# A change to a kernel

A Trainium2 kernel in raw Bass. Each change is traced through the code before it is run; then its result is given, and at the end why.

## The inputs

From the reference program:

~~~python
D_MODEL = 1024
BATCH = 1
SEQ = 256
DEPTH = 1
CHUNK = 64
HEAD_DIM = 64
N_RWKV_HEADS = 8
N_FOX_HEADS = 8
D_RWKV = N_RWKV_HEADS * HEAD_DIM
D_FOX = N_FOX_HEADS * HEAD_DIM
D_MIX = D_RWKV + D_FOX
DECAY_LORA = 64
AAA_LORA = 64
GATE_LORA = 128
R_OFF = 0
K_OFF = D_RWKV
V_OFF = 2 * D_RWKV
WD_OFF = 3 * D_RWKV
AD_OFF = WD_OFF + DECAY_LORA
GD_OFF = AD_OFF + AAA_LORA
RWKV_COLS = GD_OFF + GATE_LORA
FOX_COLS = 4 * D_FOX + N_FOX_HEADS
D_IN = RWKV_COLS + FOX_COLS
Q_BLOCK = 128
N_EXPERTS = 32
TOP_K = 4
D_EXPERT = D_MODEL
SWIGLU_ALPHA = 1.702
SWIGLU_LIMIT = 7.0
EXPERT_BLOCK = 256
NORM_EPS = 1e-6
GN_EPS = 64e-5
N_MOD = 6
kernel_name = 'hybrid_rwkv7_fox_moe_adaln_block'
_drawn_inputs = setup_inputs
def setup_inputs(seed: int = 0):
    key = jax.random.key(seed)
    ks = jax.random.split(key, 32)
    f32 = jnp.float32
    L = DEPTH
    nrm = lambda k, shape, s: jax.random.normal(k, shape, f32) * s
    gain = lambda k, shape: 1.0 + 0.05 * jax.random.normal(k, shape, f32)
    return {
        'x': nrm(ks[0], (BATCH, SEQ, D_MODEL), 1.0),
        'c': nrm(ks[1], (BATCH, D_MODEL), 1.0),
        'w_ada': nrm(ks[2], (L, D_MODEL, N_MOD * D_MODEL), D_MODEL ** -0.5),
        'b_ada': nrm(ks[3], (L, N_MOD * D_MODEL), 0.02),
        'norm1_g': gain(ks[4], (L, D_MODEL)),
        'w_in': nrm(ks[5], (L, D_MODEL, D_IN), D_MODEL ** -0.5),
        'mu_shift': jax.random.uniform(ks[6], (L, RWKV_COLS), f32),
        'w0': jax.random.uniform(ks[7], (L, D_RWKV), f32, -6.0, -1.0),
        'w2': nrm(ks[8], (L, DECAY_LORA, D_RWKV), 0.5 * DECAY_LORA ** -0.5),
        'a0': nrm(ks[9], (L, D_RWKV), 0.5),
        'a2': nrm(ks[10], (L, AAA_LORA, D_RWKV), AAA_LORA ** -0.5),
        'g2': nrm(ks[11], (L, GATE_LORA, D_RWKV), GATE_LORA ** -0.5),
        'k_k': 0.85 + nrm(ks[12], (L, D_RWKV), 0.05),
        'k_a': gain(ks[13], (L, D_RWKV)),
        'r_k': nrm(ks[14], (L, N_RWKV_HEADS, HEAD_DIM), 0.1),
        'gn_w': gain(ks[15], (L, D_RWKV)),
        'gn_b': nrm(ks[16], (L, D_RWKV), 0.02),
        'b_f': jax.random.uniform(ks[17], (L, N_FOX_HEADS), f32, 1.0, 5.0),
        'q_norm_g': gain(ks[18], (L, HEAD_DIM)),
        'k_norm_g': gain(ks[19], (L, HEAD_DIM)),
        'o_norm_g': gain(ks[20], (L, HEAD_DIM)),
        'w_out': nrm(ks[21], (L, D_MIX, D_MODEL), D_MIX ** -0.5),
        'norm2_g': gain(ks[22], (L, D_MODEL)),
        'w_router': nrm(ks[23], (L, D_MODEL, N_EXPERTS), D_MODEL ** -0.5),
        'b_router': nrm(ks[24], (L, N_EXPERTS), 0.01),
        'w_gate_up': nrm(ks[25], (L, N_EXPERTS, D_MODEL, 2 * D_EXPERT), D_MODEL ** -0.5),
        'b_gate_up': nrm(ks[26], (L, N_EXPERTS, 2 * D_EXPERT), 0.02),
        'w_down': nrm(ks[27], (L, N_EXPERTS, D_EXPERT, D_MODEL), D_EXPERT ** -0.5),
        'b_down': nrm(ks[28], (L, N_EXPERTS, D_MODEL), 0.02),
        'final_g': gain(ks[29], (D_MODEL,)),
    }
def setup_inputs(seed=0):
    import zlib
    import numpy as np
    out = dict(_drawn_inputs(seed))
    spreads = {}
    factors = {'gn_w': 2.972,
     'gn_b': 4.077,
     'q_norm_g': 4.365,
     'k_norm_g': 4.3,
     'b_router': 3.106,
     'b_gate_up': 6.822,
     'b_down': 8.0}
    for name, (base, spread) in spreads.items():
        noise = np.random.default_rng([zlib.crc32(name.encode()), seed]).standard_normal(out[name].shape)
        drawn = base * np.exp(spread * noise) if base else spread * noise
        out[name] = jnp.asarray(drawn.astype(out[name].dtype))
    for name, factor in factors.items():
        out[name] = (out[name] * factor).astype(out[name].dtype)
    return out
~~~

## The kernel

This version passes the check below. Parts that the changes do not touch are left out, as marked.

~~~python
import concourse.bass as bass
from concourse import mybir
# ... lines 3 to 8 stand in the diff
ALU = mybir.AluOpType
ACT = mybir.ActivationFunctionType
AX = mybir.AxisListType
P = 128
D = 1024
KT = D // P
T = 256
TT = T // P
HD = 64
NH = 8
NF = NH * HD // P
NC = 512
# ... lines 21 to 23 left out
NE = 32
TOPK = 4
CT = 4
CAP = P // CT
NQ = D // CT
MAXB = T // CAP
# ... lines 30 to 37 left out
LEVELS = (1, 2, 4, 8, 16, 32, 64)
BLK = 64
# ... lines 40 to 46 stand in the diff
GN_EPS = 64e-5
EXPM05 = 0.6065306597126334
ALPHA = 1.702
# ... lines 50 to 57 left out
def build(nc, x, c, w_ada, b_ada, norm1_g, w_in, mu_shift, w0, w2, a0, a2, g2, k_k, k_a, r_k, gn_w,
          gn_b, b_f, q_norm_g, k_norm_g, o_norm_g, w_out, norm2_g, w_router, b_router, w_gate_up,
          b_gate_up, w_down, b_down, final_g, out, dbg=None):
    ctx = ExitStack()
    with ctx:
        sems = {}
        def S(name):
            if name not in sems:
# ... lines 66 to 72 stand in the diff
            return nc.alloc_sbuf_tensor_at(name, list(shape), dt, offset=offset), offset + (n + 31) // 32 * 32
        class Region:
            def __init__(self, offset):
                self.at = offset
# ... lines 77 to 81 left out
        ident = both("ident", [P, P])
        items = both("items", [1, NI + 3], I32)
        n_items = both("n_items", [1, 2], I32)
        last_item = both("last_item", [1, NE], I32)
        first_item = both("first_item", [1, NE + 1], I32)
        hback = place("hback", [P, P], F32, both.at)[0]
        pos = both("pos", [P, TT, NE])
        gates = both("gates", [P, TT, NE])
        slots = both("slots", [P, CAP])
        shT = both("shT", [P, 2, CT])
        base = both.at
        SLOT = 4096
        moe = Region(base + 17 * SLOT)
        aT = moe("aT", [P, 4, 2, CAP])
# ... lines 96 to 98 left out
        evy = moe("evy", [P, NQ])
        assert moe.at <= base + 18 * SLOT
        moe = Region(base + 18 * SLOT)
        xT = moe("xT", [P, 2, CT, CAP])
        xg = moe("xg", [P, NQ])
        gatehot = moe("gatehot", [P, TT, CT, CAP])
        gate2q = moe("gate2q", [P, NQ])
        assert moe.at <= base + 19 * SLOT
        evg = place("evg", [P, NC], F32, base + 16 * SLOT + SLOT // 2)[0]
# ... lines 108 to 113 left out
        ones = moe("ones", [P, P])
        hsum = moe("hsum", [P, CAP])
        dn2 = [place(f"dn2_{u}", [P, n], F32, base + at * SLOT)[0] for u, at, n in ((0, 19, 4 * D), (2, 25, 2 * D))]
        def at_slot(n, name, shape, dt=F32, off=0):
            return place(name, shape, dt, base + n * SLOT + off)[0]
# ... lines 119 to 140 left out
        mix_f = at_slot(18, "mix_f", [P, NF, T])
# ... lines 142 to 168 left out
        osq = at_slot(10, "osq", [P, NF, T])
        qkinv = at_slot(11, "qkinv", [P, 2 * T])
        oinv = at_slot(11, "oinv", [P, T], off=2048)
# ... lines 172 to 208 left out
        Z1 = at_slot(3, "Z1", [P, NF, HD])
        ysq = at_slot(22, "ysq", [P, NF, T])
        mix_r = at_slot(23, "mix_r", [P, NF, T])
        yT = at_slot(21, "yT", [P, NF, T])
# ... lines 213 to 248 stand in the diff
        shw = rt("shw", [P, NE])
        rs2 = rt("rs2", [P, 2])
        assert rt.at <= base + 18 * SLOT
        x1q = at_slot(16, "x1q", [P, NC], off=2048)
        gate2 = at_slot(8, "gate2", [P, D])
        yo = at_slot(4, "yo", [P, TT, D])
        yq = at_slot(6, "yq", [P, D])
        ss3 = at_slot(7, "ss3", [P, 4])
        rs3 = at_slot(7, "rs3", [P, 2], off=64)
        mod_d = nc.dram_tensor("mod_rows", [4 * D], F32, kind="Internal").ap()
        cum_d = nc.dram_tensor("cum_rows", [NH * T], F32, kind="Internal").ap()
        bank = [ctx.enter_context(nc.psum_tensor(f"bank{i}", [P, NC], F32)) for i in range(8)]
# ... lines 261 to 331 left out
        fg = last[:, 3 * D:4 * D]
        def pairs(b, at=0):
            return slice(at + b, at + NC, 4)
# ... lines 335 to 342 left out
        def _(sp):
# ... lines 344 to 380 left out
            for n, u in enumerate((0, 2)):
                sp.wait_ge(S("half_used"), n + 1)
                load_dn(sp, 0, u, 0)
            sp.wait_ge(S("mixf_ready"), 3)
            load_gu_half(sp, 1, 3, 1)
# ... lines 386 to 397 stand in the diff
                    load_gu(sp, e + 1, v, p)
# ... lines 399 to 420 left out
            for n in range(2 * TT):
                t, cols = n // 2, slice(n % 2 * NC, (n % 2 + 1) * NC)
# ... lines 423 to 426 left out
        def _(pool):
            made = [0]
            def step(ins):
                made[0] += 1
                ins.then_inc(S("pool_step"), 1)
                pool.wait_ge(S("pool_step"), made[0])
            g = nc.gpsimd
            def keep(t, pattern, base_, mult, op=ALU.is_ge, fill=0.0):
                step(g.affine_select(out=t, in_=t, compare_op=op, fill=fill, base=base_,
                                     pattern=pattern, channel_multiplier=mult))
# ... lines 437 to 455 left out
            g.tensor_tensor(center[:, :], center[:, :], ident[:, :], ALU.add).then_inc(S("consts"), 1)
# ... lines 457 to 469 left out
            g.iota(slots[:, :], pattern=[[1, CAP]], base=1, channel_multiplier=0,
                   allow_small_or_imprecise_dtypes=True).then_inc(S("consts"), 1)
# ... lines 472 to 481 left out
            for part in range(4):
                hs = slice(2 * part, 2 * part + 2)
                mask = causal[:, :].unsqueeze(1).to_broadcast([P, 2, P])
                step(g.tensor_tensor(cumm[:, hs, :], cumb[:, hs, 0:P], mask, ALU.add))
                g.tensor_tensor(cumb[:, hs, P:T], cumb[:, hs, P:T], mask, ALU.add).then_inc(S("tiles_ready"), 1)
                pool.wait_ge(S("tiles_ready"), part + 1)
            pool.wait_ge(S("p_mm"), INT)
# ... lines 489 to 494 stand in the diff
            pool.dma_start(wr[:, :, :], wview(w_router[0])).then_inc(S("late2_in"), 16)
            pool.wait_ge(S("mod_out"), 16)
            for n, t in enumerate((gate1, scale2)):
                row = (0, 2)[n]
                pool.dma_start(t[:, :], mod_d[row * D:(row + 1) * D].partition_broadcast(P))\
                    .then_inc(S("late_in"), 16)
# ... lines 501 to 522 stand in the diff
                e_i = pool.value_load(items[0:1, bass.ds(i + 1, 1)], min_val=0, max_val=NE - 1)
# ... lines 524 to 526 left out
                for t in range(TT):
                    ins = g.tensor_tensor(gatehot[:, t, :, :], onehot[:, t, :].unsqueeze(1).to_broadcast([P, CT, CAP]),
# ... lines 529 to 535 stand in the diff
            with pool.Fori(1, n_it) as i:
                weigh(i)
        @block.scalar
        def _(act_e):
# ... lines 540 to 714 left out
            a.activation(mrows[:, :], bank[0][0:NROWS, :], ACT.Copy).then_inc(S("mrows_ready"), 1)
            act_e.wait_ge(S("mrows_ready"), 1)
            act_e.dma_start(mod_d.rearrange("(r n) -> r n", n=NC), mrows[:, :]).then_inc(S("mod_out"), 16)
# ... lines 718 to 721 left out
            for t in range(2):
                a.activation(osq[:, 2 * t:2 * t + 2, :], bank[2 + t][:, :].rearrange("p (m t) -> p m t", m=2),
                             ACT.Square).then_inc(S("osq"), 1)
            root(oinv, T, 4)
# ... lines 726 to 732 stand in the diff
                a.activation(rs2[:, t:t + 1], ss2[:, t:t + 1], ACT.Sqrt).then_inc(S("rms_ready"), 1)
            def square1(n):
                act_e.wait_ge(S("x1_ready"), n + 1)
                act_e.wait_ge(S("ss_ready"), TT + n)
                a.activation(x1q[:, :], x1[:, n // 2, n % 2 * NC:(n % 2 + 1) * NC], ACT.Square,
                             accum_out=ss2[:, n:n + 1]).then_inc(S("ss_ready"), 1)
# ... lines 739 to 772 stand in the diff
            def take_scat(i):
# ... lines 774 to 776 left out
                a.activation(scat[:, :], bank[3][:, T:2 * T], ACT.Copy).then_inc(S("scat_ready"), 1)
            def sigmoid(i):
                act_e.wait_ge(S("gate_ready"), i + 1)
                a.activation(sig[:, :, :, :], gated[:, :, :, :], ACT.Silu, scale=ALPHA).then_inc(S("sig_ready"), 1)
# ... lines 781 to 785 left out
            def last_slab(e, after):
                act_e.wait_ge(S("dn_mm"), 4 * after)
# ... lines 788 to 795 stand in the diff
                for p in range(2):
                    first, e = after, 2 * q + p
                    after = act_e.value_load(first_item[0:1, bass.ds(e + 1, 1)], min_val=1, max_val=NI)
# ... lines 799 to 809 left out
            a.activation(spare[:, :], ident[:, 0:1], ACT.Sqrt)
# ... lines 811 to 817 stand in the diff
            for n in range(3):
                square(n)
                if n >= 1:
                    act_e.wait_ge(S("ss_ready"), TT + 4 + n)
# ... lines 822 to 825 left out
        def _(dve):
            v = nc.vector
            made = [0]
            def step(ins):
                made[0] += 1
                ins.then_inc(S("dve_step"), 1)
                dve.wait_ge(S("dve_step"), made[0])
            def ts(out_, in_, s1, s2, op0, op1=None):
                return v.tensor_scalar(out_, in_, s1, s2, op0, op1) if op1 is not None \
                    else v.tensor_scalar(out_, in_, s1, None, op0)
            def stt(out_, in0, s, in1, op0, op1):
                return v.scalar_tensor_tensor(out=out_, in0=in0, scalar=s, in1=in1, op0=op0, op1=op1)
# ... lines 838 to 883 left out
            def pairs_of(b):
                return bank[b][:, :].rearrange("p (m t) -> p m t", m=2)
# ... lines 886 to 1020 left out
                dve.wait_ge(S("tiles_ready"), h // 2 + 1)
# ... lines 1022 to 1065 left out
            ts(yinv[:, :], bank[6][:, 0:T], 1.0 / HD, GN_EPS, ALU.mult, ALU.add).then_inc(S("hms"), 1)
# ... lines 1067 to 1075 left out
            for t in range(2):
                dve.wait_ge(S("osq"), t + 1)
# ... lines 1078 to 1178 stand in the diff
                i = ts(onehot[:, t, :], slots[:, :], pos[:, t, 0:1], None, ALU.is_equal)
            i.then_inc(S("onehot_ready"), 1)
            def take_xT(i):
                dve.wait_ge(S("xT_mm"), i + 1)
                tt(xT[:, :, :, :].rearrange("p b q c -> p (b q) c"),
# ... lines 1184 to 1209 stand in the diff
                    self.i, self.at = i, {}
                def step(self, name, ins):
                    self.at[name] = len(self.at) + 1
                    ins.then_inc(S("item_step"), 1)
                def wait(self, name):
                    dve.wait_ge(S("item_step"), self.i * K + self.at[name])
# ... lines 1216 to 1228 left out
                body.step("bias", v.tensor_copy(bias_i[:, :, :].rearrange("p b j -> p (b j)"),
                                                biasT[:, bass.ds(e, 1), :, :].rearrange("p e b j -> p (e b j)")))
            turned = bank[2][:, :].rearrange("p (b j c) -> p b j c", b=4, j=4)
            def join(i, body):
# ... lines 1233 to 1237 left out
                ts(gated[:, :, :, :], gated[:, :, :, :], LIMIT, None, ALU.min).then_inc(S("gate_ready"), 1)
                tt(ups[:, :, :, :], turned[:, :, 2:4, :],
                   bias_i[:, :, 2:4].unsqueeze(3).to_broadcast([P, 4, 2, CAP]), ALU.add).then_inc(S("tr_ev"), 1)
            def act(i, body):
# ... lines 1242 to 1247 left out
                tt(aT[:, :, :, :], sig[:, :, :, :], ups[:, :, :, :], ALU.mult).then_inc(S("aT_ready"), 1)
# ... lines 1249 to 1255 stand in the diff
                pick_bias(i, body)
# ... lines 1257 to 1269 left out
            def mean(t):
                dve.wait_ge(S("ss_ready"), TT + 4 + 2 * t + 2)
                step(ts(ss3[:, 2 * t:2 * t + 1], ss3[:, 2 * t:2 * t + 1], 1.0 / D, NORM_EPS, ALU.mult, ALU.add))
                stt(ss3[:, 2 * t:2 * t + 1], ss3[:, 2 * t + 1:2 * t + 2], 1.0 / D, ss3[:, 2 * t:2 * t + 1], ALU.mult, ALU.add)\
                    .then_inc(S("ms_ready"), 1)
            def invert(t):
                dve.wait_ge(S("rms_ready"), 6 + t)
                step(v.reciprocal(rs3[:, t:t + 1], rs3[:, t:t + 1]))
# ... lines 1278 to 1284 stand in the diff
            finish(0)
# ... lines 1286 to 1291 left out
        def _(pe):
            mm, tr = nc.tensor.matmul, nc.tensor.transpose
            pe.wait_ge(S("consts"), 1)
# ... lines 1295 to 1333 left out
            def head_sums(src, b, at=0):
                for m in range(NF):
                    i = mm(bank[b][m * CAP:(m + 1) * CAP, at:at + T], hsum[:, :], src[:, m, :], start=True, stop=True)
                i.then_inc(S("sums_mm"), 1)
            sent = [0]
            def back_heads(src, at, banks, before):
                for half in range(2):
                    for t in range(2):
                        m = 2 * half + t
                        rows = slice(m * CAP, (m + 1) * CAP)
                        i = mm(bank[banks[t]][:, half * T:half * T + T], hback[rows, :], src[rows, at:at + T],
                               start=True, stop=True)
                    i.then_inc(S("sums_mm"), 1)
                    if half == 0:
                        pe.wait_ge(S("sums_mm"), before + 1)
# ... lines 1349 to 1566 left out
            pe.wait_ge(S("tiles_ready"), 5)
# ... lines 1568 to 1619 left out
            def mix_out(n, part):
                t, j = n // 2, n % 2
                pe.wait_ge(*loaded(where[('out', j)]))
                for k in range(4):
                    src = (mix_r, mix_f)[part][:, k, t * P:(t + 1) * P]
# ... lines 1625 to 1698 stand in the diff
                pe.wait_ge(S("onehot_ready"), i + 1)
# ... lines 1700 to 1719 left out
            def gate_up(i, u, p, q):
                if u % 2 == 0:
                    pe.wait_ge(*gu_landed(u // 2, p, q))
                if u == 0:
# ... lines 1724 to 1730 stand in the diff
                pe.wait_ge(S("aT_ready"), i + 1)
                pe.wait_ge(S("y_ev"), i + 1)
                for u in range(4):
                    if u != 1:
                        pe.wait_ge(*dn_landed(u, p, q))
# ... lines 1736 to 1742 stand in the diff
                pe.wait_ge(S("gu_ev"), i + 2)
                pe.wait_ge(S("tr_ev"), i + 1)
                for b in range(4):
                    g = tr(bank[2][:, b * P:(b + 1) * P], evg[:, pairs(b)], ident[:, :])
                g.then_inc(S("turned"), 1)
            def scatter(i):
                pe.wait_ge(S("y_ev"), i + 2)
# ... lines 1750 to 1754 left out
            def scatter_part(part, last_):
# ... lines 1756 to 1780 stand in the diff
                for p in range(2):
                    e, first = 2 * q + p, after
                    after = pe.value_load(first_item[0:1, bass.ds(e + 1, 1)], min_val=0, max_val=NI)
                    with pe.Fori(first, after) as i:
                        for u in range(KT):
# ... lines 1786 to 1814 left out
~~~

## The check

Each version is built for the chip and then run in the instruction-level simulator with its race detector on. The run must end, and the outputs must be finite and agree with the reference within bounds. A version can fail by a data race, a semaphore race, a deadlock, NaN or inf, wrong values, a read of memory that it has not written, or a refusal by the build. The simulator fills memory that was never written with NaN and refuses most reads of bytes that still belong to an earlier tile.

## Change 1, to the kernel above

~~~diff
--- before.py
+++ after.py
@@ -3,6 +3,7 @@
 from contextlib import ExitStack
 F32 = mybir.dt.float32
 F32R = mybir.dt.float32r
+BF16 = mybir.dt.bfloat16
 I32 = mybir.dt.int32
 I8 = mybir.dt.int8
 U32 = mybir.dt.uint32
@@ -40,7 +41,11 @@
 GU8 = NU // 2
 STEPS = 2 * (len(LEVELS) - 1)
 SRING = 3
-WO_BANK = (4, 7, 2, 3)
+WO_BANK = (6, 5, 2, 3)
+SUM_BANK = (4, 7, 0, 1)
+ROUND = 12582912.0
+NONE = -3.0e38
+TAKEN = -3.2e38
 RING_ORDER = (2, 3, 4, 5, 0, 1)
 ORDER = (12, 13, 14, 15, 4, 5, 6, 7, 0, 1, 2, 3, 8, 9, 10, 11, 16, 17, 18, 19, 20, 21, 22, 23, 28, 29, 30, 24, 25, 26, 27)
 NORM_EPS = 1e-6
@@ -66,7 +71,7 @@
                 sems[name] = ctx.enter_context(nc.semaphore(name))
             return sems[name]
         def place(name, shape, dt, offset):
-            n = 1 if dt == I8 else 4
+            n = {I8: 1, BF16: 2}.get(dt, 4)
             for d in shape[1:]:
                 n *= d
             assert offset + n <= nc.sbuf_usable_end, (name, offset + n - nc.sbuf_usable_end)
@@ -213,36 +218,31 @@
         x1 = at_slot(4, "x1", [P, TT, D])
         gate1 = at_slot(6, "gate1", [P, D])
         shrow = at_slot(9, "shrow", [CT, 2 * P])
-        scale2 = at_slot(8, "scale2", [P, D])
-        n2g = at_slot(7, "n2g", [P, D])
+        scale2 = at_slot(7, "scale2", [P, D])
+        n2g = at_slot(8, "n2g", [P, D])
         h2 = [at_slot(n, f"h2_{t}", [P, D]) for t, n in enumerate((24, 23))]
         h2T = at_slot(12, "h2T", [P, KT, T])
         bgu = at_slot(14, "bgu", [P, NC])
+        zero = at_slot(14, "zero", [1, NC], BF16, off=2048)
         wr = at_slot(9, "wr", [P, KT, NE], off=1024)
         bdn = at_slot(9, "bdn", [P, NC], off=2048)
         gT = at_slot(9, "gT", [P, T])
         rt = Region(base + 17 * SLOT)
         brt = rt("brt", [P, NE])
-        logits = rt("logits", [P, TT, NE])
+        logits = rt("logits", [P, TT, NE + TOPK])
+        others = rt("others", [P, TT, NE + TOPK])
         top8 = rt("top8", [P, TT, 8])
-        idx8 = rt("idx8", [P, TT, 8], U32)
-        idxf = rt("idxf", [P, TT, 8])
-        texp = rt("texp", [P, TT, TOPK])
+        texp = rt("texp", [P, TT, NE])
         tsum = rt("tsum", [P, TT])
-        gk = place("gk", [P, TT, TOPK, NE], F32, rt.at)[0]
-        ge = place("ge", [P, MAXB, NE], F32, rt.at)[0]
         shprod = rt("shprod", [P, KT, NE])
         sel = rt("sel", [P, TT, NE])
         nblk = rt("nblk", [P, NE])
-        binc = rt("binc", [P, NE])
-        bexc = rt("bexc", [P, NE])
+        ends = rt("ends", [P, NE + 1])
         stri = rt("stri", [P, P])
-        iota_e = rt("iota_e", [P, NE])
         iota_p = rt("iota_p", [P, 1])
         icmp = rt("icmp", [P, NE])
-        least = rt("least", [P, MAXB])
         biasT = at_slot(16, "biasT", [P, NE, 4, 4])
-        xtmp = [at_slot(n, f"xtmp{n}", [P, NC]) for n in (16, 15)]
+        xtmp = at_slot(15, "xtmp", [P, NC])
         isum = rt("isum", [P, 1])
         ss2 = rt("ss2", [P, 4])
         shcol = rt("shcol", [P, KT])
@@ -386,12 +386,12 @@
             for j, u in enumerate((1, 3)):
                 sp.wait_ge(*used(NS - 2 + j))
                 load_dn(sp, 0, u, 0)
-            free = {7: (S("x1_ready"), 4), 4: (S("router_mm"), 1), 5: (S("bias_T"), 1), 6: (S("x1_taken"), 1),
+            free = {6: (S("x1_moved"), 4), 7: (S("h2p_ready"), 4), 4: (S("router_mm"), 1), 5: (S("bias_T"), 1),
                     2: (S("init_mm"), 1)}
-            for u in (7, 4, 5, 6, 2):
+            for u in (7, 6, 4, 5, 2):
                 sp.wait_ge(*free[u])
                 load_gu_half(sp, 1, u, 1)
-            sp.wait_ge(S("items_ready"), 4)
+            sp.wait_ge(S("items_ready"), 3)
             def next_gu(e, before, p):
                 for v in range(KT // 2):
                     sp.wait_ge(*gu_done(before, 2 * v + 1))
@@ -489,6 +489,7 @@
             g.memset(TF[HD:P, :, 0:HD], 0.0).then_inc(S("tiles_ready"), 1)
             pool.wait_ge(S("tiles_ready"), 5)
             pool.wait_ge(S("y_mm"), 3)
+            g.memset(zero[:, :], 0.0).then_inc(S("consts"), 1)
             pool.dma_start(x1[:, :, :], x[0].rearrange("(t p) n -> p t n", p=P)).then_inc(S("late_in"), 16)
             pool.wait_ge(S("s_ev"), NH)
             pool.dma_start(n2g[:, :], norm2_g[0].partition_broadcast(P)).then_inc(S("late_in"), 16)
@@ -501,22 +502,17 @@
             for q in range(CT):
                 half = q // 2
                 pool.dma_start(bdn[q * NE:(q + 1) * NE, :], b_down[0][:, half * NC:(half + 1) * NC]).then_inc(S("late2_in"), 16)
+            for q in range(CT):
+                pool.dma_start(bgu[q * NE:(q + 1) * NE, :], b_gate_up[0][:, q * NC:(q + 1) * NC]).then_inc(S("late2_in"), 16)
             pool.wait_ge(S("pr_T"), NH)
             pool.dma_start(brt[:, :], b_router[0].partition_broadcast(P)).then_inc(S("late2_in"), 16)
-            pool.dma_start(shrow[:, :], mod_d[D:2 * D].rearrange("(r n) -> r n", n=2 * P)).then_inc(S("late_in"), 16)
-            pool.dma_start(shcol[:, :], mod_d[D:2 * D].rearrange("(p k) -> p k", p=P)).then_inc(S("late_in"), 16)
-            pool.dma_start(shprod[:, :, :], w_router[0].rearrange("(p k) e -> p k e", p=P)).then_inc(S("late_in"), 16)
-            pool.wait_ge(S("shw_ready"), 1)
+            pool.dma_start(shrow[:, :], mod_d[D:2 * D].rearrange("(r n) -> r n", n=2 * P)).then_inc(S("shift_in"), 16)
+            pool.dma_start(shcol[:, :], mod_d[D:2 * D].rearrange("(p k) -> p k", p=P)).then_inc(S("shift_in"), 16)
+            pool.dma_start(shprod[:, :, :], w_router[0].rearrange("(p k) e -> p k e", p=P)).then_inc(S("shift_in"), 16)
+            pool.wait_ge(S("scale_ready"), 1)
             pool.dma_start(gate2[:, :], mod_d[3 * D:4 * D].partition_broadcast(P)).then_inc(S("late2_in"), 16)
-            for q in range(CT):
-                pool.dma_start(bgu[q * NE:(q + 1) * NE, :], b_gate_up[0][:, q * NC:(q + 1) * NC]).then_inc(S("late2_in"), 16)
             step(g.memset(stri[:, :], 1.0))
             keep(stri[:, :], [[1, P]], -1, -1)
-            g.iota(iota_e[:, :], pattern=[[1, NE]], base=0, channel_multiplier=0,
-                   allow_small_or_imprecise_dtypes=True).then_inc(S("consts"), 1)
-            step(g.iota(least[:, :], pattern=[[CAP, MAXB]], base=0, channel_multiplier=0,
-                        allow_small_or_imprecise_dtypes=True))
-            g.memset(least[:, 0:1], -1.0).then_inc(S("consts"), 1)
             g.iota(iota_p[:, :], pattern=[[0, 1]], base=-1, channel_multiplier=1,
                    allow_small_or_imprecise_dtypes=True).then_inc(S("consts"), 1)
             def weigh(i):
@@ -529,7 +525,7 @@
                                           gates[:, t, bass.ds(e_i, 1)].unsqueeze(2).to_broadcast([P, CT, CAP]),
                                           ALU.mult)
                 ins.then_inc(S("gatehot_ready"), 1)
-            pool.wait_ge(S("items_ready"), 5)
+            pool.wait_ge(S("items_ready"), 4)
             n_it = pool.value_load(n_items[0:1, 0:1], min_val=0, max_val=NI - NE) + NE
             pool.wait_ge(S("moe_free"), 1)
             weigh(0)
@@ -726,7 +722,7 @@
             def take_h2(t, n):
                 act_e.wait_ge(S("h2_T"), 2 * t + n + 1)
                 a.activation(h2T[:, 4 * n:4 * n + 4, t * P:(t + 1) * P],
-                             bank[(0, 1, 0, 1)[2 * t + n]][:, :].rearrange("p (k t) -> p k t", k=4), ACT.Copy)\
+                             bank[(0, 1, 6)[2 * t + n]][:, :].rearrange("p (k t) -> p k t", k=4), ACT.Copy)\
                  .then_inc(S("h2T_ready"), 1)
             def root2(t):
                 act_e.wait_ge(S("ms_ready"), 2 + t)
@@ -739,34 +735,37 @@
             square1(0)
             square1(1)
             root2(0)
-            take_h2(0, 0)
-            take_h2(0, 1)
             def scale_rows(t):
                 act_e.wait_ge(S("rms_ready"), 3 + 2 * t)
                 act_e.wait_ge(S("h2_T"), 2 * t + 2)
                 act_e.wait_ge(S("h2p_ready"), 2 * t + 2)
                 a.activation(h2[t][:, :], h2[t][:, :], ACT.Copy, scale=rs2[:, t:t + 1]).then_inc(S("h2_ready"), 1)
             square1(2)
+            take_h2(0, 0)
+            take_h2(0, 1)
             take_h2(1, 0)
-            scale_rows(0)
-            take_h2(1, 1)
             square1(3)
             act_e.wait_ge(S("ms_ready"), 3)
             a.activation(rs2[:, 1:2], ss2[:, 2:3], ACT.Sqrt).then_inc(S("rms_ready"), 1)
-            scale_rows(1)
+            act_e.wait_ge(S("opened"), 4)
+            for n in (2, 3):
+                a.activation(bank[SUM_BANK[n]][:, :], x1[:, 1, (n - 2) * NC:(n - 1) * NC], ACT.Copy).then_inc(S("x1_moved"), 1)
             act_e.wait_ge(S("tdiff"), 1)
             a.activation(texp[:, :, :], texp[:, :, :], ACT.Exp).then_inc(S("texp_ready"), 1)
-            act_e.wait_ge(S("late2_in"), 16 * 11)
-            for j in range(CT):
-                rows = slice(j * CAP, (j + 1) * CAP)
-                i = a.activation(gate2q[rows, :], gate2[rows, j * NQ:(j + 1) * NQ], ACT.Copy, scale=1.0 / ALPHA)
-            i.then_inc(S("tiles_ready"), 1)
+            scale_rows(0)
+            scale_rows(1)
+            act_e.wait_ge(S("bias_T"), 1)
+            bT = bank[6][:, :].rearrange("p (b j e) -> p e b j", j=4, e=NE)
+            for half in range(2):
+                pair = slice(2 * half, 2 * half + 2)
+                i = a.activation(biasT[:, :, :, pair], bT[:, :, :, pair], ACT.Identity, bias=float(half))
+            i.then_inc(S("biasT_ready"), 1)
             act_e.wait_ge(S("gT_mm"), 1)
-            a.activation(gT[:, :], bank[3][:, 0:T], ACT.Copy).then_inc(S("gT_ready"), 1)
+            a.activation(gT[:, :], bank[6][:, 0:T], ACT.Copy).then_inc(S("gT_ready"), 1)
             def take_gu(i):
                 act_e.wait_ge(S("gu_mm"), 8 * i + 8)
                 act_e.wait_ge(S("turned"), i + 1)
-                a.activation(evg[:, :], bank[0][:, :], ACT.Copy).then_inc(S("gu_ev"), 1)
+                a.activation(evg[:, :], bank[5][:, :], ACT.Copy).then_inc(S("gu_ev"), 1)
             def take_xg(i):
                 act_e.wait_ge(S("xg_mm"), i + 1)
                 a.activation(xg[:, :], bank[3][:, 0:NQ], ACT.Copy).then_inc(S("xg_ready"), 1)
@@ -788,8 +787,13 @@
                 load_dn(act_e, e + 1, 3, 0)
             act_e.wait_ge(S("moe_free"), 1)
             take_xg(0)
+            act_e.wait_ge(S("late2_in"), 16 * 11)
+            for j in range(CT):
+                rows = slice(j * CAP, (j + 1) * CAP)
+                i = a.activation(gate2q[rows, :], gate2[rows, j * NQ:(j + 1) * NQ], ACT.Copy, scale=1.0 / ALPHA)
+            i.then_inc(S("gate2_ready"), 1)
             act_e.wait_ge(S("init_mm"), 1)
-            act_e.wait_ge(S("items_ready"), 5)
+            act_e.wait_ge(S("items_ready"), 4)
             a.activation(sig[:, 0, 0, 0:1], ident[:, 0:1], ACT.Silu)
             with act_e.Fori(0, NE // 2 - 1) as q:
                 after = act_e.value_load(first_item[0:1, bass.ds(2 * q, 1)], min_val=0, max_val=NI)
@@ -811,7 +815,7 @@
             act_e.wait_ge(S("scattered"), after + 1)
             def square(n):
                 t, cols = n // 2, slice(n % 2 * NC, (n % 2 + 1) * NC)
-                a.activation(yq[:, cols], bank[4 + n][:, :], ACT.Square, accum_out=ss3[:, n:n + 1]).then_inc(S("ss_ready"), 1)
+                a.activation(yq[:, cols], bank[SUM_BANK[n]][:, :], ACT.Square, accum_out=ss3[:, n:n + 1]).then_inc(S("ss_ready"), 1)
             def root3(t):
                 act_e.wait_ge(S("ms_ready"), 4 + t)
                 a.activation(rs3[:, t:t + 1], ss3[:, 2 * t:2 * t + 1], ACT.Sqrt).then_inc(S("rms_ready"), 1)
@@ -1078,101 +1082,88 @@
                 tt(mix_f[:, 2 * t:2 * t + 2, :], pairs_of(2 + t), pf[:, 12 + 2 * t:14 + 2 * t, :], ALU.mult)\
                     .then_inc(S("mixf_ready"), 1)
             dve.wait_ge(S("sums_mm"), 17)
-            ts(oinv[:, :], bank[5][:, 0:T], 1.0 / HD, NORM_EPS, ALU.mult, ALU.add).then_inc(S("hms"), 1)
+            ts(oinv[:, :], bank[0][:, 0:T], 1.0 / HD, NORM_EPS, ALU.mult, ALU.add).then_inc(S("hms"), 1)
             inverse(oinv, T, 4)
             dve.wait_ge(S("mixf_ready"), 2)
             dve.wait_ge(S("sums_mm"), 19)
             for t in range(2):
-                i = tt(mix_f[:, t::2, :], mix_f[:, t::2, :], pairs_of((1, 5)[t]), ALU.mult)
+                i = tt(mix_f[:, t::2, :], mix_f[:, t::2, :], pairs_of((1, 0)[t]), ALU.mult)
             i.then_inc(S("mixf_ready"), 1)
-            dve.wait_ge(S("late_in"), 16 * 7)
-            step(stt(scale2[:, :], scale2[:, :], 1.0, n2g[:, :], ALU.add, ALU.mult))
-            tt(h2[0][:, :], x1[:, 0, :], scale2[:, :], ALU.mult)
-            step(tt(n2g[:, :], gate1[:, :], scale2[:, :], ALU.mult))
-            step(tt(shprod[:, :, :], shprod[:, :, :], shcol[:, :].unsqueeze(2).to_broadcast([P, KT, NE]), ALU.mult))
-            v.tensor_reduce(shw[:, :], shprod[:, :, :].rearrange("p k e -> p e k"), AX.X, ALU.add)
-            dve.wait_ge(S("half_used"), 2)
-            tt(h2[1][:, :], x1[:, 1, :], scale2[:, :], ALU.mult).then_inc(S("shw_ready"), 1)
-            def add_router_rows(n):
+            dve.wait_ge(S("late_in"), 16 * 4)
+            stt(scale2[:, :], scale2[:, :], 1.0, n2g[:, :], ALU.add, ALU.mult).then_inc(S("scale_ready"), 1)
+            dve.wait_ge(S("scale_ready"), 1)
+            def add_mix(n):
                 t, j = n // 2, n % 2
                 cols = slice(j * NC, (j + 1) * NC)
                 dve.wait_ge(S("wo_mm"), n + 1)
-                step(tt(xtmp[0][:, :], bank[WO_BANK[n]][:, :], n2g[:, cols], ALU.mult))
-                tt(h2[t][:, cols], h2[t][:, cols], xtmp[0][:, :], ALU.add).then_inc(S("h2p_ready"), 1)
-                dve.wait_ge(S("h2p_ready"), n + 1)
-            def add_mix(n):
-                t, j = n // 2, n % 2
-                cols = slice(j * NC, (j + 1) * NC)
-                step(tt(xtmp[1][:, :], bank[WO_BANK[n]][:, :], gate1[:, cols], ALU.mult))
-                tt(x1[:, t, cols], x1[:, t, cols], xtmp[1][:, :], ALU.add).then_inc(S("x1_ready"), 1)
-            for n in range(2):
-                add_router_rows(n)
-                add_mix(n)
-            add_router_rows(2)
+                step(tt(xtmp[:, :], bank[WO_BANK[n]][:, :], gate1[:, cols], ALU.mult))
+                tt(x1[:, t, cols], xtmp[:, :], x1[:, t, cols], ALU.add).then_inc(S("x1_ready"), 1)
+                dve.wait_ge(S("x1_ready"), n + 1)
+                tt(h2[t][:, cols], x1[:, t, cols], scale2[:, cols], ALU.mult).then_inc(S("h2p_ready"), 1)
+                if n < 2:
+                    dve.wait_ge(S("opened"), 2)
+                    v.tensor_copy(bank[SUM_BANK[n]][:, :], x1[:, t, cols]).then_inc(S("x1_moved"), 1)
+            for t in range(TT):
+                v.memset(logits[:, t, NE:], NONE)
+            v.memset(ends[:, 0:1], 0.0)
+            add_mix(0)
+            dve.wait_ge(S("shift_in"), 16 * 3)
+            step(tt(shprod[:, :, :], shprod[:, :, :], shcol[:, :].unsqueeze(2).to_broadcast([P, KT, NE]), ALU.mult))
+            v.tensor_reduce(shw[:, :], shprod[:, :, :].rearrange("p k e -> p e k"), AX.X, ALU.add).then_inc(S("shw_ready"), 1)
+            add_mix(1)
+            add_mix(2)
             dve.wait_ge(S("ss_ready"), TT + 2)
             step(ts(ss2[:, 0:1], ss2[:, 0:1], 1.0 / D, NORM_EPS, ALU.mult, ALU.add))
             stt(ss2[:, 0:1], ss2[:, 1:2], 1.0 / D, ss2[:, 0:1], ALU.mult, ALU.add).then_inc(S("ms_ready"), 1)
-            add_mix(2)
-            dve.wait_ge(S("rms_ready"), 2)
-            v.reciprocal(rs2[:, 0:1], rs2[:, 0:1]).then_inc(S("rms_ready"), 1)
             dve.wait_ge(S("late2_in"), 16 * 11)
             for half in range(2):
                 rows = slice(half * 2 * NE, (half + 1) * 2 * NE)
                 i = tt(bdn[rows, :], bdn[rows, :], gate2[rows, half * NC:(half + 1) * NC], ALU.mult)
             i.then_inc(S("tiles_ready"), 1)
-            add_router_rows(3)
+            dve.wait_ge(S("rms_ready"), 2)
+            v.reciprocal(rs2[:, 0:1], rs2[:, 0:1]).then_inc(S("rms_ready"), 1)
             add_mix(3)
-            dve.wait_ge(S("x1_ready"), 4)
+            dve.wait_ge(S("h2_T"), 4)
+            v.tensor_copy(h2T[:, 4:KT, P:T], bank[2][:, :].rearrange("p (k t) -> p k t", k=4)).then_inc(S("h2T_last"), 1)
             v.memset(scat[:, :], 0.0).then_inc(S("scat_ready"), 1)
-            dve.wait_ge(S("ss_ready"), TT + 3)
+            dve.wait_ge(S("shw_mm"), 1)
+            v.tensor_copy(shT[:, :, :], bank[5][:, 3 * NE:3 * NE + KT].rearrange("p (b q) -> p b q", b=2))
+            tt(shw[:, :], bank[5][:, 2 * NE:3 * NE], brt[:, :], ALU.add)
+            dve.wait_ge(S("ss_ready"), TT + 4)
             step(ts(ss2[:, 2:3], ss2[:, 2:3], 1.0 / D, NORM_EPS, ALU.mult, ALU.add))
-            dve.wait_ge(S("consts"), 6)
-            dve.wait_ge(S("shw_mm"), 1)
-            v.tensor_copy(shT[:, :, :], bank[5][:, NE:NE + KT].rearrange("p (b q) -> p b q", b=2))
-            step(tt(shw[:, :], bank[5][:, 0:NE], brt[:, :], ALU.add))
-            dve.wait_ge(S("ss_ready"), TT + 4)
             stt(ss2[:, 2:3], ss2[:, 3:4], 1.0 / D, ss2[:, 2:3], ALU.mult, ALU.add).then_inc(S("ms_ready"), 1)
             dve.wait_ge(S("rms_ready"), 4)
             v.reciprocal(rs2[:, 1:2], rs2[:, 1:2]).then_inc(S("rms_ready"), 1)
             dve.wait_ge(S("rms_ready"), 5)
             dve.wait_ge(S("router_mm"), 1)
             for t in range(TT):
-                i = stt(logits[:, t, :], bank[6][:, t * NE:(t + 1) * NE], rs2[:, t:t + 1], shw[:, :], ALU.mult, ALU.add)
+                i = stt(logits[:, t, 0:NE], bank[3][:, t * NE:(t + 1) * NE], rs2[:, t:t + 1], shw[:, :], ALU.mult, ALU.add)
             step(i)
             for t in range(TT):
-                i = v.max(top8[:, t, :], logits[:, t, :])
+                i = v.max(top8[:, t, :], logits[:, t, 0:NE])
             step(i)
+            tt(texp[:, :, :], logits[:, :, 0:NE], top8[:, :, 0:1].to_broadcast([P, TT, NE]), ALU.subtract)\
+                .then_inc(S("tdiff"), 1)
+            step(v.memset(top8[:, :, TOPK:], NONE))
             for t in range(TT):
-                i = v.max_index(idx8[:, t, :], top8[:, t, :], logits[:, t, :])
+                i = v.match_replace(others[:, t, :], in_to_replace=top8[:, t, :], in_values=logits[:, t, :], imm_value=TAKEN)
             step(i)
-            step(v.tensor_copy(idxf[:, :, :], idx8[:, :, :]))
-            tt(texp[:, :, :], top8[:, :, 0:TOPK], top8[:, :, 0:1].to_broadcast([P, TT, TOPK]), ALU.subtract)\
-                .then_inc(S("tdiff"), 1)
-            for t in range(TT):
-                i = tt(gk[:, t, :, :], iota_e[:, :].unsqueeze(1).to_broadcast([P, TOPK, NE]),
-                       idxf[:, t, 0:TOPK].unsqueeze(2).to_broadcast([P, TOPK, NE]), ALU.is_equal)
-            step(i)
-            v.tensor_reduce(sel[:, :, :], gk[:, :, :, :].rearrange("p t k e -> p t e k"), AX.X, ALU.add)\
-                .then_inc(S("sel_ready"), 1)
+            tt(sel[:, :, :], others[:, :, 0:NE], logits[:, :, 0:NE], ALU.not_equal).then_inc(S("sel_ready"), 1)
+            dve.wait_ge(S("sel_ready"), 1)
             dve.wait_ge(S("texp_ready"), 1)
+            step(tt(texp[:, :, :], texp[:, :, :], sel[:, :, :], ALU.mult))
             step(v.tensor_reduce(tsum[:, :], texp[:, :, :], AX.X, ALU.add))
             step(v.reciprocal(tsum[:, :], tsum[:, :]))
-            step(tt(texp[:, :, :], texp[:, :, :], tsum[:, :].unsqueeze(2).to_broadcast([P, TT, TOPK]), ALU.mult))
-            for t in range(TT):
-                i = tt(gk[:, t, :, :], gk[:, t, :, :],
-                       texp[:, t, :].unsqueeze(2).to_broadcast([P, TOPK, NE]), ALU.mult)
-            step(i)
-            v.tensor_reduce(gates[:, :, :], gk[:, :, :, :].rearrange("p t k e -> p t e k"), AX.X, ALU.add)\
+            tt(gates[:, :, :], texp[:, :, :], tsum[:, :].unsqueeze(2).to_broadcast([P, TT, NE]), ALU.mult)\
                 .then_inc(S("sel_ready"), 1)
             v.memset(bias_i[:, :, :], 0.0).then_inc(S("moe_free"), 1)
             dve.wait_ge(S("rank_mm"), 1)
-            dve.wait_ge(S("sel_ready"), 2)
-            step(tt(ge[:, :, :], bank[2][:, 2 * NE:3 * NE].unsqueeze(1).to_broadcast([P, MAXB, NE]),
-                    least[:, :].unsqueeze(2).to_broadcast([P, MAXB, NE]), ALU.is_gt))
-            step(v.tensor_reduce(nblk[:, :], ge[:, :, :].rearrange("p j e -> p e j"), AX.X, ALU.add))
-            step(v.tensor_tensor_scan(binc[:, :], ones[:, 0:NE], nblk[:, :], 0.0, ALU.mult, ALU.add))
-            step(tt(bexc[:, :], binc[:, :], nblk[:, :], ALU.subtract))
-            step(stt(pos[:, :, :], bexc[:, :].unsqueeze(1).to_broadcast([P, TT, NE]), float(CAP),
+            step(ts(nblk[:, :], bank[5][:, 2 * NE:3 * NE], 1.0, 15.25, ALU.max, ALU.add))
+            step(ts(nblk[:, :], nblk[:, :], 1.0 / CAP, ROUND, ALU.mult, ALU.add))
+            step(ts(nblk[:, :], nblk[:, :], -ROUND, None, ALU.add))
+            step(v.tensor_tensor_scan(ends[:, 1:NE + 1], ones[:, 0:NE], nblk[:, :], 0.0, ALU.mult, ALU.add))
+            dve.wait_ge(S("rank_mm"), 2)
+            step(stt(pos[:, :, :], ends[:, 0:NE].unsqueeze(1).to_broadcast([P, TT, NE]), float(CAP),
                      bank[2][:, 0:TT * NE].rearrange("p (t e) -> p t e", t=TT), ALU.mult, ALU.add))
             step(stt(pos[:, :, :], pos[:, :, :], 1.0, sel[:, :, :], ALU.add, ALU.mult))
             for t in range(TT):
@@ -1184,26 +1175,19 @@
                    bank[3][:, 0:T].rearrange("p (b q c) -> p (b q) c", b=2, q=CT),
                    shT[:, :, :].rearrange("p b q -> p (b q)").unsqueeze(2).to_broadcast([P, 2 * CT, CAP]), ALU.add)\
                     .then_inc(S("xT_ready"), 1)
-            step(ts(icmp[:, :], binc[:, :], iota_p[:, 0:1], None, ALU.is_le))
+            step(ts(icmp[:, :], ends[:, 1:NE + 1], iota_p[:, 0:1], None, ALU.is_le))
             step(v.tensor_reduce(isum[:, :], icmp[:, :], AX.X, ALU.add))
             ts(isum[:, :], isum[:, :], float(NE - 1), None, ALU.min).then_inc(S("sel_ready"), 1)
-            ts(last_item[:, :], binc[0:1, :], -1.0, None, ALU.add).then_inc(S("items_ready"), 1)
-            ts(n_items[:, :], binc[0:1, NE - 1:NE].to_broadcast([1, 2]), float(-NE), None, ALU.add).then_inc(S("items_ready"), 1)
-            v.memset(first_item[:, 0:1], 0).then_inc(S("items_ready"), 1)
-            v.tensor_copy(first_item[:, 1:NE + 1], binc[0:1, :]).then_inc(S("items_ready"), 1)
-            dve.wait_ge(S("bias_T"), 1)
-            bT = bank[1][:, :].rearrange("p (b j e) -> p b j e", j=4, e=NE)
-            for j in range(4):
-                i = ts(biasT[:, :, :, j].rearrange("p e b -> p b e"), bT[:, :, j, :], float(j // 2),
-                       None, ALU.add)
-            i.then_inc(S("biasT_ready"), 1)
+            v.tensor_copy(first_item[:, :], ends[0:1, :]).then_inc(S("items_ready"), 1)
+            ts(n_items[:, :], ends[0:1, NE:NE + 1].to_broadcast([1, 2]), float(-NE), None, ALU.add).then_inc(S("items_ready"), 1)
+            ts(last_item[:, :], ends[0:1, 1:NE + 1], -1.0, None, ALU.add).then_inc(S("items_ready"), 1)
             take_xT(0)
-            dve.wait_ge(S("rank_mm"), 2)
+            dve.wait_ge(S("rank_mm"), 3)
             v.tensor_copy(items[:, :], bank[2][0:1, 3 * P:3 * P + NI + 3]).then_inc(S("items_ready"), 1)
             v.memset(evy[:, :], 0.0).then_inc(S("turned"), 1)
-            dve.wait_ge(S("items_ready"), 5)
+            dve.wait_ge(S("items_ready"), 4)
             dve.wait_ge(S("biasT_ready"), 1)
-            dve.wait_ge(S("tiles_ready"), 7)
+            dve.wait_ge(S("gate2_ready"), 1)
             K = KSTEPS
             class Body:
                 def __init__(self, i):
@@ -1249,7 +1233,7 @@
             def take_y(i):
                 dve.wait_ge(S("dn_mm"), 4 * i + 4)
                 dve.wait_ge(S("scattered"), i + 1)
-                tt(evy[:, :], bank[1][:, 0:NQ], gate2q[:, :], ALU.mult).then_inc(S("y_ev"), 1)
+                tt(evy[:, :], bank[6][:, 0:NQ], gate2q[:, :], ALU.mult).then_inc(S("y_ev"), 1)
             def item(i):
                 body = Body(i)
                 pick_tokens(i, body)
@@ -1278,7 +1262,7 @@
             def finish(n):
                 t, cols = n // 2, slice(n % 2 * NC, (n % 2 + 1) * NC)
                 dve.wait_ge(S("ss_ready"), TT + 5 + n)
-                stt(yo[:, t, cols], bank[4 + n][:, :], rs3[:, t:t + 1], fg[:, cols], ALU.mult, ALU.mult)\
+                stt(yo[:, t, cols], bank[SUM_BANK[n]][:, :], rs3[:, t:t + 1], fg[:, cols], ALU.mult, ALU.mult)\
                     .then_inc(S("out_ready"), 1)
             mean(0)
             invert(0)
@@ -1625,74 +1609,71 @@
                     i = mm(bank[WO_BANK[n]][:, :], src, raw[:, slot_of(where[('out', j)]), 4 * part + k, :],
                            start=part == 0 and k == 0, stop=part == 1 and k == 3)
                 return i
+            def open_sums(ns):
+                for n in ns:
+                    mm(bank[SUM_BANK[n]][:, :], zero[:, 0:P], zero[:, :], start=True, stop=False).then_inc(S("opened"), 1)
+            pe.wait_ge(S("consts"), 4)
+            open_sums((0, 1))
             pe.wait_ge(S("mixr_ready"), 1)
             mix_out(0, 0)
             turn_probs(7)
             attend(7)
             mix_out(1, 0)
             pe.wait_ge(S("osq"), 2)
-            head_sums(osq, 5)
+            head_sums(osq, 0)
             pe.wait_ge(S("mixf_ready"), 2)
             mix_out(2, 0).then_inc(S("half_used"), 1)
             pe.wait_ge(S("inv_ready"), 4)
-            back_heads(oinv, 0, (1, 5), 17)
+            back_heads(oinv, 0, (1, 0), 17)
             mix_out(3, 0).then_inc(S("half_used"), 1)
             pe.wait_ge(S("mixf_ready"), 3)
             def turn_h2(t, n):
                 pe.wait_ge(S("h2p_ready"), 2 * t + n + 1)
-                if t:
-                    pe.wait_ge(S("h2T_ready"), n + 1)
                 for k in range(4):
-                    i = tr(bank[(0, 1, 0, 1)[2 * t + n]][:, k * P:(k + 1) * P],
+                    i = tr(bank[(0, 1, 6, 2)[2 * t + n]][:, k * P:(k + 1) * P],
                            h2[t][:, (4 * n + k) * P:(4 * n + k + 1) * P], ident[:, :])
                 i.then_inc(S("h2_T"), 1)
             def route(t):
                 for k in range(KT):
-                    if k % 4 == 0:
-                        pe.wait_ge(S("h2T_ready"), 2 * t + k // 4 + 1)
-                    i = mm(bank[6][:, t * NE:(t + 1) * NE], h2T[:, k, t * P:(t + 1) * P], wr[:, k, :],
+                    if (t, k) == (1, 4):
+                        pe.wait_ge(S("h2T_last"), 1)
+                    elif k % 4 == 0:
+                        pe.wait_ge(S("h2T_ready"), 2 + t)
+                    i = mm(bank[3][:, t * NE:(t + 1) * NE], h2T[:, k, t * P:(t + 1) * P], wr[:, k, :],
                            start=(k == 0), stop=(k == KT - 1))
                 return i
-            def open_out(n):
-                pe.wait_ge(S("x1_ready"), n + 1)
-                i = mm(bank[4 + n][:, :], ident[:, :], x1[:, n // 2, n % 2 * NC:(n % 2 + 1) * NC], start=True, stop=False)
-                return i
-            for n in range(3):
+            for n in range(4):
                 mix_out(n, 1).then_inc(S("wo_mm"), 1)
             turn_h2(0, 0)
             turn_h2(0, 1)
-            mix_out(3, 1).then_inc(S("wo_mm"), 1)
+            pe.wait_ge(S("shw_ready"), 1)
+            pe.wait_ge(S("shift_in"), 16 * 3)
+            for b in range(2):
+                tr(bank[5][:, 3 * NE + b * CT:3 * NE + (b + 1) * CT], shrow[:, b:2 * P:2], ident[0:CT, 0:CT])
+            mm(bank[5][:, 2 * NE:3 * NE], ones[:, :], shw[:, :], start=True, stop=True).then_inc(S("shw_mm"), 1)
             turn_h2(1, 0)
-            pe.wait_ge(S("shw_ready"), 1)
-            pe.wait_ge(S("late_in"), 16 * 7)
-            for b in range(2):
-                tr(bank[5][:, NE + b * CT:NE + (b + 1) * CT], shrow[:, b:2 * P:2], ident[0:CT, 0:CT])
-            mm(bank[5][:, 0:NE], ones[:, :], shw[:, :], start=True, stop=True).then_inc(S("shw_mm"), 1)
+            pe.wait_ge(S("late2_in"), 16 * 11)
+            pe.wait_ge(S("x1_ready"), 4)
             route(0)
             turn_h2(1, 1)
-            open_out(0)
+            open_sums((2, 3))
             route(1).then_inc(S("router_mm"), 1)
-            pe.wait_ge(S("late2_in"), 16 * 11)
-            pe.wait_ge(S("h2T_ready"), 4)
             for b in range(4):
-                i = tr(bank[1][:, b * P:(b + 1) * P], bgu[:, pairs(b)], ident[:, :])
+                i = tr(bank[6][:, b * P:(b + 1) * P], bgu[:, pairs(b)], ident[:, :])
             i.then_inc(S("bias_T"), 1)
-            pe.wait_ge(S("tdiff"), 1)
-            open_out(1)
-            open_out(2)
             pe.wait_ge(S("sel_ready"), 1)
-            pe.wait_ge(S("consts"), 6)
-            mm(bank[2][:, 2 * NE:3 * NE], ones[:, :], sel[:, 0, :], start=True, stop=False)
-            mm(bank[2][:, 2 * NE:3 * NE], ones[:, :], sel[:, 1, :], start=False, stop=True)
+            pe.wait_ge(S("consts"), 5)
+            mm(bank[5][:, 2 * NE:3 * NE], ones[:, :], sel[:, 0, :], start=True, stop=False)
+            mm(bank[5][:, 2 * NE:3 * NE], ones[:, :], sel[:, 1, :], start=False, stop=True).then_inc(S("rank_mm"), 1)
             mm(bank[2][:, 0:NE], stri[:, :], sel[:, 0, :], start=True, stop=True)
             mm(bank[2][:, NE:2 * NE], ones[:, :], sel[:, 0, :], start=True, stop=False)
             mm(bank[2][:, NE:2 * NE], stri[:, :], sel[:, 1, :], start=False, stop=True)\
                 .then_inc(S("rank_mm"), 1)
-            open_out(3).then_inc(S("x1_taken"), 1)
             pe.wait_ge(S("sel_ready"), 2)
+            pe.wait_ge(S("biasT_ready"), 1)
             for t in range(TT):
                 for q in range(CT):
-                    i = mm(bank[3][q * NE:(q + 1) * NE, t * P:(t + 1) * P], gates[:, t, :], ident[:, :],
+                    i = mm(bank[6][q * NE:(q + 1) * NE, t * P:(t + 1) * P], gates[:, t, :], ident[:, :],
                            start=True, stop=True)
             i.then_inc(S("gT_mm"), 1)
             def gather(i):
@@ -1724,7 +1705,7 @@
                     pe.wait_ge(S("xT_ready"), i + 1)
                     pe.wait_ge(S("gu_ev"), i + 1)
                 for j in range(CT):
-                    g = mm(bank[0][j * CAP:(j + 1) * CAP, :], xT[:, u % 2, u // 2, :],
+                    g = mm(bank[5][j * CAP:(j + 1) * CAP, :], xT[:, u % 2, u // 2, :],
                            gu_slab(u, p)[:, j * NC:(j + 1) * NC], start=u == 0, stop=u == KT - 1)
                 g.then_inc(S("gu_mm"), 1)
             def down(i, p, q):
@@ -1736,7 +1717,7 @@
                     for k in (2 * u, 2 * u + 1):
                         for j in range(CT):
                             at = (k % 2) * D + j * NQ
-                            g = mm(bank[1][j * CAP:(j + 1) * CAP, 0:NQ], aT[:, k % 4, k // 4, :],
+                            g = mm(bank[6][j * CAP:(j + 1) * CAP, 0:NQ], aT[:, k % 4, k // 4, :],
                                    dn_slab(u, p)[:, at:at + NQ], start=k == 0, stop=k == KT - 1)
                     g.then_inc(S("dn_mm"), 1)
             def turn(i):
@@ -1756,25 +1737,25 @@
                 for j in range(CT):
                     t = (j + part) % TT
                     rows = slice(j * CAP, (j + 1) * CAP)
-                    o = bank[4 + 2 * t + j // 2][:, (j % 2) * NQ:(j % 2 + 1) * NQ]
+                    o = bank[SUM_BANK[2 * t + j // 2]][:, (j % 2) * NQ:(j % 2 + 1) * NQ]
                     g = mm(o, scat[rows, t * P:(t + 1) * P], evy[rows, :], start=False, stop=last_)
                 return g
             pe.wait_ge(S("moe_free"), 1)
             pe.wait_ge(S("h2_ready"), TT)
-            pe.wait_ge(S("gT_ready"), 1)
             gather(0)
             pe.wait_ge(S("sel_ready"), 3)
             mm(bank[2][0:1, 3 * P:4 * P], isum[:, 0:1], ident[:, :], start=True, stop=True).then_inc(S("rank_mm"), 1)
             turn_tokens(0)
             pe.wait_ge(S("gT_ready"), 1)
-            pe.wait_ge(S("tiles_ready"), 7)
+            pe.wait_ge(S("tiles_ready"), 6)
+            pe.wait_ge(S("x1_moved"), 4)
             for t in range(TT):
                 for half in range(NOUT):
                     q, r = 2 * t + half, 2 * half + t
                     rows = slice(r * NE, (r + 1) * NE)
-                    mm(bank[4 + q][:, :], gT[rows, t * P:(t + 1) * P], bdn[rows, :],
+                    mm(bank[SUM_BANK[q]][:, :], gT[rows, t * P:(t + 1) * P], bdn[rows, :],
                        start=False, stop=False).then_inc(S(("gu_ev", "y_ev", "tr_ev", "init_mm")[q]), 1)
-            pe.wait_ge(S("items_ready"), 4)
+            pe.wait_ge(S("items_ready"), 3)
             pe.wait_ge(S("biasT_ready"), 1)
             with pe.Fori(0, NE // 2) as q:
                 after = pe.value_load(first_item[0:1, bass.ds(2 * q, 1)], min_val=0, max_val=NI)
~~~

### Trace

1. Hunks in order.
 - Constants: BF16 is added, `WO_BANK` becomes (6, 5, 2, 3), `SUM_BANK` is (4, 7, 0, 1), and ROUND, NONE and TAKEN are added.
 - `place`: a bf16 element is 2 bytes.
 - Layout: scale2 moves to slot 7 and n2g to slot 8. `zero` is [1,512] bf16 in slot 14 at +2048. Router scratch is reshaped, and there is one xtmp in slot 15.
 - SP: `free` and its order change; items_ready goes from 4 to 3.
 - Pool: zero memset; bgu DMAs come earlier; new semaphores shift_in and scale_ready; iota_e and least are dropped.
 - ACT: bank changes, x1 copied to banks 0 and 1, biasT and gT from bank 6, and gate2q moved behind `take_xg(0)` with gate2_ready.
 - DVE: `add_mix` computes h2 from x1, top-k uses match_replace, block counts use rounding, and there are fewer items_ready increments.
 - PE: `open_sums`, moved banks, tiles_ready 6, x1_moved 4.

2. Is `zero` legal and clear of its neighbours? bgu takes 512*4 = 2048 bytes at slot 14; `zero` takes 512*2 = 1024 bytes after it. h2T takes 8*256*4 = 8192 bytes, slots 12 and 13. There is no overlap. The removed Pool code carried two `consts` increments (iota_e and least), and iota_p was the sixth. So three come before; zero is the fourth and iota_p the fifth. PE waits for 4 and then 5, which matches.

3. Do the opened banks accumulate correctly? A start matmul of zeros over 512 columns and 128 output partitions clears and then sets the bits. An engine copy leaves the bits alone, by the Trainium skill's PSUM page, and later matmuls with start=False then add. `dve.wait_ge(S("opened"), 2)` and ACT's wait for 4 put the copies behind the opening. PE's `pe.wait_ge(S("x1_moved"), 4)` covers both engines' two increments. The arithmetic of the sums holds. Earlier tenants of banks 4 and 7 are in lines not printed; nothing is concluded there.

4. Are the reused banks drained?
 - Bank 0 and 1 transposes are read by take_h2(0,·). `route(0)` waits h2T_ready 2 before `open_sums((2, 3))`.
 - Bank 6 takes turn_h2(1,0) after h2p_ready 3, so add_mix(0) has read it. Its bias transposes follow h2T_ready 3 in route(1).
 - Bank 2 is rewritten by ranks only after h2T_last.
 - Bank 3 is routed into only after x1_ready 4.
 - Bank 5 is written for shw after turn_h2(0,1) saw h2p_ready 2.
 - gT in bank 6 waits biasT_ready. These orders close on waits.

5. Does anything deadlock around the mix? PE issues all four `mix_out(n, 1)` first, so DVE can run add_mix(0) to add_mix(2). ACT's square1(2) needs x1_ready 3 and is met. late2_in totals wr 1 + bdn 4 + bgu 4 + brt 1 + gate2 1 = 11. gate2 waits scale_ready, which DVE raises before add_mix. DVE's add_mix(3) needs nothing from route. h2_T 4 follows from h2p_ready 4 and h2T_ready 2. ACT then reaches opened 4 and tdiff. No cycle is visible.

6. Is selection right? Columns 32 to 35 hold NONE, and top8[4:] becomes NONE after the tdiff read of column 0. match_replace therefore marks four real values plus the padding; `not_equal` over 32 columns gives a 0/1 mask. The exponentials of all 32 differences are at most 1, masked and normalised. For blocks: a count of 0 or 1 gives 16.25/32 = 0.508, rounding to 1; 32 gives 1.477, rounding to 1; 33 gives 1.508, rounding to 2. ends[0] is memset to 0. Values hold.

7. Which slots do SP's slabs take? A slab is [P, 4*512] fp32 = 8192 bytes, two slots, and eight slabs fill slots 0 to 15. The old and new waits fix the mapping: u=4 on router_mm is h2T (12, 13), u=5 on bias_T is bgu and xtmp (14, 15), and u=3 on mixf_ready is osq and oinv (10, 11). u=6 on x1_moved is x1 (4, 5), and u=7 on h2p_ready is gate1 and scale2 (6, 7). u=2 on init_mm is then slots 8 and 9, with gT and bdn, the operands of those matmuls, and gate2 in slot 8. The slab address line is not printed, but every freeing condition fits 4 + 2*(u mod 6).

8. Are u=6 and u=7 safe? ACT's squares precede its copies on its queue, and DVE's h2 read is behind h2p_ready 4, which SP awaits first for u=7. For u=5, the last xtmp read precedes h2p_ready 4, and the zero matmuls precede the bias_T transposes on PE. Closed.

9. Is u=2 safe? It overwrites gate2, 1024*4 = 4096 bytes in slot 8. Its readers are DVE's bdn product and ACT's `gate2[rows, j * NQ:(j + 1) * NQ]`. Formerly ACT raised tiles_ready after the gate2q copies and PE waited `tiles_ready, 7` before the init matmuls; init_mm thus implied that ACT had read gate2. Now PE waits `tiles_ready, 6`, which only the bdn product raises. ACT's copies raise gate2_ready, and the printed waiter is DVE alone, before its items.

10. Does another edge replace it? PE's remaining waits before init are gT_ready, x1_moved and, at most, xg_ready through turn_tokens(0). ACT raises all of these before gate2q, which now follows `take_xg(0)`. ACT's own `act_e.wait_ge(S("init_mm"), 1)` stands after the copies and holds back nothing of PE or SP. So once take_xg(0) is done, PE can transpose, run the four init matmuls and raise init_mm while ACT is still copying, or still waiting late2_in, already met. SP waits `(S("init_mm"), 1)` and issues the DMA into slots 8 and 9. A DMA write and ACT reads of gate2 have no order. Finding: write-after-read race on gate2.

11. Other places. gate2 overwrites n2g only after scale_ready, raised by n2g's reader. evy's product reads gate2q behind gate2_ready. items_ready has increments 3 and then 1, so waits of 3 and 4 match.

12. Weighing: values, space and progress look sound. The lost edge from ACT's gate2 read to init_mm holds on every schedule as a missing order, even where the copies happen to finish in time. The forecast is a data race between SP's slab load and ACT's gate2q copies; the remaining doubt is the unprinted slab address and any wait inside `load_gu_half`.

Verdict before the run: it fails with a data race (chance of passing: 20 in 100).

### Result

The version failed with a data race.

~~~text
RaceCondition: Single-core race (core 0)
WRITE(odd1_210) without proper synchronization with prior op READ(gate2_200) which is Activation instruction #168, but this WRITE is only synchronized with Activation instructions through #167. The current op is SDMA packets on HWDGE queue of SP (qSPDynamicHW) engines 0,1,2,3,4,5,6,7,8,9,10,11,12,13,14,15 (#47 on engine 0).
Prior Instruction I-1167 : ACT Activation wait:S[late2_in]>=176 out=[dt.float32@gate2q_67_set:[[256, 32], [1, 256]]] in=[dt.float32@gate2_200_set:[[1024, 32], [1, 256]], 0, 0.5875440658049353, 0] func=ActivationFunctionType.Copy 
Current Instruction I-300 :  SP DMACopy wait:S[init_mm]>=1 out=[dt.float32@odd1_210_set:[[4096, 128], [1, 2048]]] in=[dt.float32@in_w_gate_up_set+2621440:[[4096, 128], [1, 2048]]] queue=qSPDynamicHW mode=Copy oob_is_err=True cce_op=AluOpType.bypass single_packet=False ant_dge_precooked=True  update:S[gu_loaded1_1]+=16
~~~

## Trying a fix

Step 10 found this race. READ(gate2_200), I-1167 on ACT, is a gate2q copy; WRITE(odd1_210), I-300 from SP, is the u=2 load after `init_mm`>=1. SP needs `gate2_ready` too; waiting there spares PE's init matmuls a wait on data they do not read.

~~~diff
--- before.py
+++ after.py
@@ -391,4 +391,6 @@
             for u in (7, 6, 4, 5, 2):
                 sp.wait_ge(*free[u])
+                if u == 2:
+                    sp.wait_ge(S("gate2_ready"), 1)
                 load_gu_half(sp, 1, u, 1)
             sp.wait_ge(S("items_ready"), 3)
~~~

`gate2_ready` rises once, on the last of the four gate2q copies, so the u=2 load follows all ACT reads, and `init_mm` still covers gT and bdn. ACT needs only `xg_mm` and the met `late2_in` count to raise it, and neither visibly needs this load, so no deadlock is expected. No count or space changes. The remaining risk is a later fault in the moved banks or item loop that the first run did not reach. Chance of passing: 84 in 100.

The patched version passed the check.

The pass confirms that the added wait clears the reported race; the patched version was not run on a chip. It cures the fault: SP loads u = 2 only after ACT's last gate2q copy. It gives up that load's overlap with the copies. PE could instead wait before the init matmuls. The forecast's "ACT needs only `xg_mm` and the met `late2_in` count" is false: `moe_free` and ACT's earlier waits precede them.

## Why change 1 failed

The deciding rule is that a DMA write and another engine's read of the same bytes need a semaphore order. The Trainium skill's big-picture page calls unsynced concurrent access to the same memory a real hazard, so a chip could put w_gate_up data into gate2q. Before the change PE's `tiles_ready` 7 carried that order into `init_mm`. Whether the load ever arrives that early on a chip was not run.

The trace in hindsight. The forecast before the first run was right. Steps 9 and 10 decided it.

Step 7 rested on an unprinted address line. The message confirms the overlap of u = 2 with gate2. The formula "4 + 2*(u mod 6)" fits u = 2 to 7, the slabs whose freeing waits are printed, but it cannot serve all of "eight slabs fill slots 0 to 15": it puts u = 0 on slot 4 with u = 6.

Step 10's "PE's remaining waits before init are gT_ready, x1_moved" is incomplete: `moe_free` 1, `h2_ready` TT, `onehot_ready` 1 in `gather(0)` and `sel_ready` 3 stand there too. "ACT raises all of these" is false for x1_moved: two of its four increments are DVE's. None of these waits orders the gate2q copies. The same step's "still waiting late2_in, already met" contradicts itself: PE waits for `late2_in` 16 * 11 before `route(0)`, so by the init matmuls that wait cannot hold ACT.

The patched version leaves PE's waits as the change set them and orders SP's load directly.

To carry over. When a change moves a read's increment onto another semaphore or lowers a wait's count, recheck every later write, by a DMA or by an engine, that reuses those bytes and took its order from that wait, directly or through a chain of semaphores; here the chain ran through `init_mm`.
